# Hybrid trunk layer: gated recurrence, causal attention, memory attention, convolutional FFN

A Trainium2 kernel in Tile, and a series of changes to it. Each change is traced through the code, then its result is given.

The kernel streams its projection weights as 74 units of [128, 2048], listed by `PLAN` and stacked by `lay_out`, through the three `wraw` slots. ScalarE and VectorE split each unit into a rounded part `whi` and a remainder `wlo`, and TensorE forms each product with a unit from three terms that accumulate in a PSUM bank. `ahead()` keeps DMAs up to four units and splits up to two units in front of the unit in use. The recurrent branch, the causal attention and the memory attention are gated, merged and added to the input; the FFN then accumulates its down projection in four banks over twelve steps and a final norm writes `out`. Tile's dependencies and the slots of each tag order the engines.

## The inputs

The reference program's inputs, by name, type and shape:

~~~text
x: float32 [1, 256, 1024]
mem: float32 [1, 256, 1024]
mix_norm_gain: float32 [1, 1024]
w_in: float32 [1, 1024, 6144]
lru_conv_w: float32 [1, 4, 512]
lru_conv_b: float32 [1, 512]
lru_w_a: float32 [1, 8, 64, 64]
lru_b_a: float32 [1, 8, 64]
lru_w_x: float32 [1, 8, 64, 64]
lru_b_x: float32 [1, 8, 64]
lru_lambda: float32 [1, 512]
mem_norm_gain: float32 [1, 1024]
w_mem_kv: float32 [1, 1024, 1024]
w_branch: float32 [1, 3, 512, 1024]
w_out: float32 [1, 1024, 1024]
ffn_norm_gain: float32 [1, 1024]
w_ffn_gate: float32 [1, 1024, 3072]
w_ffn_up: float32 [1, 1024, 3072]
ffn_conv_w: float32 [1, 3, 3072]
ffn_conv_b: float32 [1, 3072]
w_ffn_down: float32 [1, 3072, 1024]
final_norm_gain: float32 [1024]
~~~

## The kernel

This version passes the check below.

~~~python
from contextlib import ExitStack
import concourse.bass as bass
import concourse.tile as tile
from concourse import mybir
from concourse._compat import with_exitstack
from concourse.masks import make_identity
F32 = mybir.dt.float32
F32R = mybir.dt.float32r
AF = mybir.ActivationFunctionType
OP = mybir.AluOpType
AX = mybir.AxisListType
PSUM = bass.MemoryType.PSUM
D = 1024
S = 256
KC = 8
EPS = 1e-6
UW = 2048
PP = {}
_o = 0
for _n, _w in (("g1", 8), ("gm", 8), ("g2", 8), ("cw", 16), ("cb", 4), ("ba", 4), ("bx", 4), ("lam", 4),
               ("fw", 72), ("fb", 24)):
    PP[_n] = (_o, _o + _w)
    _o += _w
NPP = _o
def unit_plan():
    plan = []
    def t_units(src, c0, n):
        for i in range(n):
            plan.append(("T", src, c0 + 256 * i))
    def n_units(src, c0, k0, k1):
        for k in range(k0, k1, 4):
            plan.append(("N", src, c0, k))
    def gate(n, half):
        n_units(win, 3072 + n * D + half * 512, 0, 8)
    def branch(n, half):
        n_units(("w_branch", n), half * 512, 0, 4)
    win = ("w_in",)
    mkv = ("w_mem_kv",)
    n_units(win, 0, 0, 8)
    t_units(win, 1024, 2)
    t_units(win, 1536, 2)
    gate(1, 0)
    n_units(win, 2048, 0, 8)
    t_units(win, 512, 2)
    t_units(win, 2560, 2)
    t_units(mkv, 0, 2)
    n_units(mkv, 512, 0, 8)
    gate(0, 0)
    gate(2, 0)
    branch(1, 0)
    branch(0, 0)
    gate(1, 1)
    branch(2, 0)
    branch(1, 1)
    gate(0, 1)
    branch(0, 1)
    gate(2, 1)
    branch(2, 1)
    for k in (0, 4):
        for c in (0, 512):
            n_units(("w_out",), c, k, k + 4)
    for f in range(12 + LAG):
        if f < 12:
            t_units(("w_ffn_gate",), 256 * f, 1)
            t_units(("w_ffn_up",), 256 * f, 1)
        if f >= LAG:
            plan.append(("D", ("w_ffn_down",), f - LAG))
    return plan
LAG = 2
PAD = 232
WARM = 9
PLAN = unit_plan()
NU = len(PLAN)
@with_exitstack
def hybrid_trunk(ctx: ExitStack, tc: tile.TileContext, ws, xt, xn, mt, mn, pp, lw, fg, out):
    nc = tc.nc
    V, A, T, G = nc.vector, nc.scalar, nc.tensor, nc.gpsimd
    cst = ctx.enter_context(tc.tile_pool(name="cst", bufs=1))
    cst.tile([128, PAD], F32, name="pad")
    wp = ctx.enter_context(tc.tile_pool(name="wp", bufs=3))
    a8p = ctx.enter_context(tc.tile_pool(name="a8p", bufs=4))
    pm = ctx.enter_context(tc.tile_pool(name="pm", bufs=4, space=PSUM))
    pa = ctx.enter_context(tc.tile_pool(name="pa", bufs=4, space=PSUM))
    def mm_bank():
        t = pm.tile([128, 512], F32, name="mm")
        return t
    def ac_bank():
        t = pa.tile([128, 512], F32, name="ac")
        return t
    def a8(nm):
        t = a8p.tile([128, KC, S], F32R, name=nm, tag="a8")
        return t
    def v3(b):
        return b.rearrange("p (a t) -> p a t", a=2)
    raw, hi, lo = {}, {}, {}
    st = {"dma": 0, "spl": 0, "u": 0}
    LA_D, LA_S = 4, 2
    def dma_next(parts=1):
        u = st["dma"]
        r = wp.tile([128, UW], F32, name="wraw")
        w = UW // parts
        for i in range(parts):
            nc.sync.dma_start(r[:, i * w:(i + 1) * w], ws[u, :, i * w:(i + 1) * w])
        raw[u] = r
        st["dma"] += 1
    def split_next(parts=1):
        u = st["spl"]
        h = wp.tile([128, UW], F32R, name="whi")
        l = wp.tile([128, UW], F32R, name="wlo")
        w = UW // parts
        for i in range(parts):
            s = slice(i * w, (i + 1) * w)
            A.copy(h[:, s], raw[u][:, s])
            V.tensor_sub(l[:, s], raw[u][:, s], h[:, s].bitcast(F32))
        hi[u], lo[u] = h, l
        st["spl"] += 1
    def next_unit():
        u = st["u"]
        st["u"] += 1
        assert st["spl"] > u
        return u
    def ahead():
        u = st["u"] - 1
        while st["dma"] <= min(u + LA_D, NU - 1):
            dma_next()
        while st["spl"] <= min(u + LA_S, NU - 1):
            split_next()
    def t_half(u, banks, rh, rl, k0, k1):
        wh = hi[u].rearrange("p (k c) -> p k c", k=KC)
        wl = lo[u].rearrange("p (k c) -> p k c", k=KC)
        for m in range(2):
            c = slice(m * 128, (m + 1) * 128)
            for k in range(k0, k1):
                T.matmul(banks[m], lhsT=wh[:, k, c], rhs=rh[:, k, :], start=(k == 0), stop=False)
                T.matmul(banks[m], lhsT=wh[:, k, c], rhs=rl[:, k, :], start=False, stop=False)
                T.matmul(banks[m], lhsT=wl[:, k, c], rhs=rh[:, k, :], start=False, stop=(k == KC - 1))
    def t_unit(rh, rl, bank=mm_bank):
        b = bank()
        t_half(next_unit(), [b[:, :S], b[:, S:]], rh, rl, 0, KC)
        return b
    def w_half(u, banks, hc, k0, k1):
        wh = hi[u].rearrange("p (k c) -> p k c", k=KC)
        wl = lo[u].rearrange("p (k c) -> p k c", k=KC)
        for m in range(2):
            c = slice(m * 128, (m + 1) * 128)
            for k in range(k0, k1):
                x = hc[k // 4][:, k % 4]
                if k:
                    T.matmul(banks[m][:, :S], lhsT=wl[:, k, c], rhs=x[:, 0, :], start=False, stop=False)
                T.matmul(banks[m], lhsT=wh[:, k, c], rhs=x.rearrange("p a t -> p (a t)"), start=(k == 0),
                         stop=(k == KC - 1))
                if not k:
                    T.matmul(banks[m][:, :S], lhsT=wl[:, k, c], rhs=x[:, 0, :], start=False, stop=False)
    def n_unit(ah, al, banks, k0, first, last, mid=None):
        u = next_unit()
        wh = hi[u].rearrange("p (k c) -> p k c", k=4)
        wl = lo[u].rearrange("p (k c) -> p k c", k=4)
        for t in range(2):
            for k in range(4):
                s = slice(t * 128, (t + 1) * 128)
                T.matmul(banks[t], lhsT=ah[:, k0 + k, s], rhs=wh[:, k, :], start=first and k == 0, stop=False)
                T.matmul(banks[t], lhsT=ah[:, k0 + k, s], rhs=wl[:, k, :], start=False, stop=False)
                T.matmul(banks[t], lhsT=al[:, k0 + k, s], rhs=wh[:, k, :], start=False, stop=last and k == 3)
            if t == 0 and mid is not None:
                mid()
    def inv_sqrt(r, v, t):
        A.activation(t, v, AF.Sqrt)
        V.reciprocal(r, t)
        V.tensor_mul(t, r, r)
        V.tensor_mul(t, t, v)
        V.tensor_scalar(t, t, -0.5, 1.5, op0=OP.mult, op1=OP.add)
        V.tensor_mul(r, r, t)
    def rstd_of(ss, name):
        v = cst.tile([128, 2], F32, name=name + "v")
        r = cst.tile([128, 2], F32, name=name)
        t = cst.tile([128, 2], F32, name=name + "t")
        V.tensor_scalar(v, ss, 1.0 / D, EPS, op0=OP.mult, op1=OP.add)
        inv_sqrt(r, v, t)
        return r
    def row_bc(r, name, bank=ac_bank, pool=cst):
        b = bank()
        for t in range(2):
            T.transpose(b[:, t * 128:(t + 1) * 128], r[:, t:t + 1].to_broadcast([128, 128]), ident)
        o = pool.tile([128, S], F32, name=name)
        V.tensor_copy(o, b[:, :S])
        return o
    def par(n, i):
        if n == "g1":
            return xr[:, i:i + 1]
        o = PP[n][0] + i
        return ppa[:, o - 8:o - 7] if o < PB else ppb[:, o - PB:o - PB + 1]
    mid = ExitStack()
    ip = mid.enter_context(tc.tile_pool(name="ip", bufs=1))
    xr = ip.tile([128, 8 + KC * S], F32, name="xr", tag="sc", bufs=1)
    r0 = [wp.tile([128, UW], F32, name="wraw") for _ in range(2)]
    KS = [(k, k + 1) for k in range(KC)]
    for a, b in KS:
        n = 2 if a == 0 else 1
        x0 = 8 + a * S if a else 0
        nc.sync.dma_start(xr[:, x0:8 + b * S], xt[:, x0:8 + b * S])
        c0, c1 = 512 * (a % 4), 512 * (a % 4 + b - a)
        for i in range(n):
            w = (c1 - c0) // n
            nc.sync.dma_start(r0[a // 4][:, c0 + i * w:c0 + i * w + w], ws[a // 4, :, c0 + i * w:c0 + i * w + w])
    raw[0], raw[1] = r0
    st["dma"] = 2
    dma_next(2)
    dma_next()
    x2 = cst.tile([128, 2, D], F32, name="x2")
    nc.sync.dma_start(x2, xn)
    PB = PP["lam"][0]
    ppa = cst.tile([128, PB - 8], F32, name="ppa")
    nc.sync.dma_start(ppa, pp[:, 8:PB])
    ppb = cst.tile([128, NPP - PB], F32, name="ppb")
    warm = cst.tile([128, 128], F32, name="warm")
    V.memset(warm, 1.0)
    act0 = cst.tile([128, 1], F32, name="act0")
    A.activation(act0, warm[:, :1], AF.Sqrt)
    wb = mm_bank()
    for _ in range(WARM):
        T.matmul(wb[:, :128], lhsT=warm, rhs=warm, start=True, stop=True)
    ident = cst.tile([128, 128], F32, name="ident")
    make_identity(nc, ident)
    def s4(nm, dt=F32, sh=(128, 4, S)):
        t = ip.tile(list(sh), dt, name=nm, tag="s4", bufs=15)
        return t
    dist = cst.tile([128, 384], F32, name="dist")
    lws = s4("lws", sh=(128, 8, 128))
    ip.tile([128, 2, S], F32, name="home", tag="tmp2", bufs=6)
    xa = ip.tile([128, 4, S + 3], F32, name="xa")
    G.memset(xa, 0.0)
    G.iota(dist[:, 0:128], pattern=[[1, 128]], base=0, channel_multiplier=-1, allow_small_or_imprecise_dtypes=True)
    G.iota(dist[:, 128:384], pattern=[[1, 256]], base=-128, channel_multiplier=-1,
           allow_small_or_imprecise_dtypes=True)
    for c0, c1, b in ((0, 128, 0), (128, 384, 128)):
        G.affine_select(out=dist[:, c0:c1], in_=dist[:, c0:c1], pattern=[[-1, c1 - c0]],
                        compare_op=OP.is_ge, fill=-1e30, base=b, channel_multiplier=1)
    xh, xl = a8("xh"), a8("xl")
    h0 = [wp.tile([128, UW], F32R, name="whi") for _ in range(2)]
    l0 = [wp.tile([128, UW], F32R, name="wlo") for _ in range(2)]
    b0 = [mm_bank() for _ in range(4)]
    for a, b in KS:
        for k in range(a, b):
            xk = xr[:, 8 + k * S:8 + k * S + S]
            A.activation(xh[:, k, :], xk, AF.Copy, scale=par("g1", k))
            V.scalar_tensor_tensor(xl[:, k, :], xk, par("g1", k), xh[:, k, :].bitcast(F32),
                                   op0=OP.mult, op1=OP.subtract)
        h, l, r = h0[a // 4], l0[a // 4], r0[a // 4]
        for k in range(a, b):
            n = 2 if k == 0 else 1
            w = 512 // n
            for i in range(n):
                s = slice(512 * (k % 4) + i * w, 512 * (k % 4) + i * w + w)
                A.copy(h[:, s], r[:, s])
                V.tensor_sub(l[:, s], r[:, s], h[:, s].bitcast(F32))
            for m in range(4):
                c = slice(512 * (k % 4) + m * 128, 512 * (k % 4) + m * 128 + 128)
                T.matmul(b0[m][:, :S], lhsT=h[:, c], rhs=xh[:, k, :], start=(k == 0), stop=False)
                T.matmul(b0[m][:, :S], lhsT=h[:, c], rhs=xl[:, k, :], start=False, stop=False)
                T.matmul(b0[m][:, :S], lhsT=l[:, c], rhs=xh[:, k, :], start=False, stop=(k == KC - 1))
    st["spl"] = st["u"] = 2
    split_next(2)
    ahead()
    sq = s4("sq", sh=(128, D))
    ss1 = cst.tile([128, 2], F32, name="ss1")
    for t in range(2):
        A.activation(sq, x2[:, t, :], AF.Square, accum_out=ss1[:, t:t + 1])
    rs1 = rstd_of(ss1, "rs1")
    nc.sync.dma_start(lws, lw)
    bq = t_unit(xh, xl, ac_bank)
    ahead()
    bq1 = t_unit(xh, xl, ac_bank)
    ahead()
    rb1 = row_bc(rs1, "rb1")
    rbx = rb1[:, None, :].to_broadcast([128, 2, S])
    for m in range(4):
        V.tensor_mul(xa[:, m, 3:], b0[m][:, :S], rb1)
    qT = s4("qT")
    def q_evac(i, bk):
        V.scalar_tensor_tensor(qT[:, 2 * i:2 * i + 2, :], v3(bk), 0.125, rbx, op0=OP.mult, op1=OP.mult)
    xc = s4("xc")
    def conv(b):
        A.activation(xc[:, b, :], xa[:, b, 3:3 + S], AF.Identity, scale=par("cw", 12 + b), bias=par("cb", b))
        for k in (2, 1, 0):
            V.scalar_tensor_tensor(xc[:, b, :], xa[:, b, k:k + S], par("cw", 4 * k + b), xc[:, b, :],
                                   op0=OP.mult, op1=OP.add)
    q_evac(0, bq)
    q_evac(1, bq1)
    conv(0)
    conv(1)
    kT = s4("kT")
    def k_unit(i):
        bk = t_unit(xh, xl, ac_bank if i == 0 else mm_bank)
        ahead()
        V.tensor_mul(kT[:, 2 * i:2 * i + 2, :], v3(bk), rbx)
    nc.sync.dma_start(ppb, pp[:, PB:])
    k_unit(0)
    conv(2)
    conv(3)
    k_unit(1)
    lam = ppb[:, 0:4]
    e, z, y, q, n8 = [cst.tile([128, 4], F32, name=f"sp{i}") for i in range(5)]
    def softplus_a():
        V.tensor_scalar(e, lam, -1.0, None, op0=OP.mult)
        V.tensor_tensor(z, e, lam, op=OP.min)
        A.activation(e, z, AF.Exp)
        V.tensor_scalar(y, lam, -1.0, 0.0, op0=OP.mult, op1=OP.max)
    def softplus_b():
        V.tensor_scalar(z, e, 2.0, None, op0=OP.add)
        V.reciprocal(z, z)
        V.tensor_mul(z, z, e)
        V.tensor_mul(q, z, z)
        V.memset(e, 1.0 / 19.0)
        for c in (17, 15, 13, 11, 9, 7, 5, 3, 1):
            V.tensor_mul(e, e, q)
            V.tensor_scalar(e, e, 1.0 / c, None, op0=OP.add)
        V.tensor_mul(e, e, z)
        V.scalar_tensor_tensor(y, e, 2.0, y, op0=OP.mult, op1=OP.add)
        V.tensor_scalar(n8, y, -8.0, None, op0=OP.mult)
        V.tensor_scalar(q, y, 8.0, None, op0=OP.mult)
    def split(nm, src, sh=(128, 4, S)):
        h, l = s4(nm + "h", F32R, sh), s4(nm + "l", F32R, sh)
        A.copy(h, src)
        V.tensor_sub(l, src, h.bitcast(F32))
        return h, l
    def mm3(o, lh, ll, rh, rl, start=True, stop=True):
        T.matmul(o, lhsT=lh, rhs=rh, start=start, stop=False)
        T.matmul(o, lhsT=lh, rhs=rl, start=False, stop=False)
        T.matmul(o, lhsT=ll, rhs=rh, start=False, stop=stop)
    lwh, lwl = split("lw", lws, (128, 8, 128))
    xch, xcl = split("xc", xc)
    p8 = q
    rg, ig = s4("rg"), s4("ig")
    def lru_gate(w, g):
        dst, bn = ((rg, "ba"), (ig, "bx"))[w]
        bb = ac_bank()
        for m in range(2):
            b = 2 * g + m
            mm3(bb[:, m * S:(m + 1) * S], lwh[:, 4 * w + b, :], lwl[:, 4 * w + b, :], xch[:, b, :], xcl[:, b, :])
        for m in range(2):
            b = 2 * g + m
            A.activation(dst[:, b, :], bb[:, m * S:(m + 1) * S], AF.Sigmoid, bias=par(bn, b))
    gts = {}
    def gate_units(n, half, mid1=None):
        gb = [mm_bank(), mm_bank()]
        n_unit(xh, xl, gb, 0, True, False)
        ahead()
        if mid1 is not None:
            mid1()
        n_unit(xh, xl, gb, 4, False, True)
        ahead()
        gt = s4("gt", sh=(128, 2, 512))
        for t in range(2):
            A.activation(gt[:, t, :], gb[t], AF.Sigmoid, scale=rs1[:, t:t + 1])
        gts[n, half] = gt
    def lru_gates():
        for w in range(2):
            for g in range(2):
                lru_gate(w, g)
    gate_units(1, 0, lru_gates)
    softplus_a()
    softplus_b()
    sc = ip.tile([128, 8, 384], F32, name="sc", tag="sc", bufs=1)
    mx = cst.tile([128, 2, 8], F32, name="mx")
    sm = cst.tile([128, 2, 8], F32, name="sm")
    HP = (slice(0, 64), slice(64, 128))
    def moba_qk(i):
        bb = [ac_bank(), ac_bank()]
        for c0, q0, nk in ((0, 0, 128), (128, 128, 256)):
            for b, p in zip(bb, HP):
                T.matmul(b[:, c0:c0 + nk], lhsT=qT[p, i, q0:q0 + 128], rhs=kT[p, i, 0:nk], start=True, stop=True)
        for e, b in enumerate(bb):
            h = 2 * i + e
            V.scalar_tensor_tensor(sc[:, h, :], dist, 2.0 ** -(h + 1), b[:, :384], op0=OP.mult, op1=OP.add)
    def moba_max(h0, h1):
        V.tensor_reduce(mx[:, 0, h0:h1], sc[:, h0:h1, 0:128], axis=AX.X, op=OP.max, negate=True)
        V.tensor_reduce(mx[:, 1, h0:h1], sc[:, h0:h1, 128:384], axis=AX.X, op=OP.max, negate=True)
    def moba_exp(h0, h1):
        for h in range(h0, h1):
            for t, (c0, c1) in enumerate(((0, 128), (128, 384))):
                A.activation(sc[:, h, c0:c1], sc[:, h, c0:c1], AF.Exp, bias=mx[:, t, h:h + 1],
                             accum_out=sm[:, t, h:h + 1])
    rsum = cst.tile([128, 2, 8], F32, name="rsum")
    def moba_norm(h0, h1):
        V.reciprocal(rsum[:, :, h0:h1], sm[:, :, h0:h1])
        for t, (c0, c1) in enumerate(((0, 128), (128, 384))):
            V.tensor_mul(sc[:, h0:h1, c0:c1], sc[:, h0:h1, c0:c1],
                         rsum[:, t, h0:h1, None].to_broadcast([128, h1 - h0, c1 - c0]))
    ssm = cst.tile([128, 2], F32, name="ssm")
    mnat = wp.tile([128, 2, D], F32, name="mnat", tag="wraw")
    nc.sync.dma_start(mnat, mn)
    sqm = s4("sqm", sh=(128, D))
    for t in range(2):
        A.activation(sqm, mnat[:, t, :], AF.Square, accum_out=ssm[:, t:t + 1])
    rsm = rstd_of(ssm, "rsm")
    vn = s4("vn", sh=(128, 2, 512))
    vb = [mm_bank(), mm_bank()]
    n_unit(xh, xl, vb, 0, True, False)
    ahead()
    for i in range(2):
        moba_qk(i)
    moba_max(0, 4)
    n_unit(xh, xl, vb, 4, False, True)
    ahead()
    for t in range(2):
        A.activation(vn[:, t, :], vb[t], AF.Copy, scale=rs1[:, t:t + 1])
    for i in range(2, 4):
        moba_qk(i)
    moba_max(4, 8)
    moba_exp(0, 4)
    th, av = s4("th"), s4("av")
    ga_t = s4("ga_t")
    def ga_unit(i):
        bk = t_unit(xh, xl)
        ahead()
        V.tensor_mul(ga_t[:, 2 * i:2 * i + 2, :], v3(bk), rbx)
    mh, ml = a8("mh"), a8("ml")
    mr = wp.tile([128, KC, S], F32, name="mr", tag="wraw")
    nc.sync.dma_start(mr, mt)
    def mem_split(k):
        A.activation(mh[:, k, :], mr[:, k, :], AF.Copy, scale=par("gm", k))
        V.scalar_tensor_tensor(ml[:, k, :], mr[:, k, :], par("gm", k), mh[:, k, :].bitcast(F32),
                               op0=OP.mult, op1=OP.subtract)
    ga_unit(0)
    moba_exp(4, 8)
    for k in range(4):
        mem_split(k)
    m2 = rg
    ga_unit(1)
    for b in range(4):
        A.activation(th[:, b, :], rg[:, b, :], AF.Tanh, scale=p8[:, b:b + 1])
    for b in range(4):
        A.activation(av[:, b, :], rg[:, b, :], AF.Exp, scale=n8[:, b:b + 1])
    G.tensor_mul(m2, av, av)
    G.tensor_mul(ig, ig, xc)
    for k in range(4, 8):
        mem_split(k)
    pvb = {}
    pts = {}
    def moba_pt(h):
        b = ac_bank()
        for i in range(3):
            T.transpose(b[:, i * 128:(i + 1) * 128], sc[:, h, i * 128:(i + 1) * 128], ident)
        p = ip.tile([128, 384], F32, name="pT", tag="tmp2", bufs=6)
        A.copy(p, b[:, :384])
        pts[h] = p
    def moba_pv(i):
        o = pvb[i // 2][:, (i % 2) * S:(i % 2) * S + S]
        for t, c0, c1, q0 in ((0, 0, 256, 0), (1, 256, 384, 128)):
            for e, p in enumerate(HP):
                h = 2 * i + e
                T.matmul(o[p, q0:], lhsT=vn[:, t, h * 64:h * 64 + 64], rhs=pts[h][:, c0:c1], start=(t == 0),
                         stop=(t == 1))
    def tmp2(nm, dt=F32):
        t = ip.tile([128, 2, S], dt, name=nm, tag="tmp2", bufs=6)
        return t
    def evac_split(h, l, i, bk, rbx_):
        t = tmp2("ev")
        d = slice(2 * i, 2 * i + 2)
        V.tensor_mul(t, v3(bk), rbx_)
        A.copy(h[:, d, :], t)
        V.tensor_sub(l[:, d, :], t, h[:, d, :].bitcast(F32))
    qxh, qxl = s4("qxh", F32R), s4("qxl", F32R)
    pvb[0], pvb[1] = ac_bank(), ac_bank()
    def qx_unit(i):
        bk = t_unit(xh, xl)
        ahead()
        evac_split(qxh, qxl, i, bk, rbx)
    qx_unit(0)
    V.scalar_tensor_tensor(m2, m2, 1.0, th, op0=OP.add, op1=OP.mult)
    A.activation(m2, m2, AF.Sqrt)
    V.tensor_mul(m2, m2, ig)
    hs = th
    for b in range(4):
        V.tensor_tensor_scan(hs[:, b, :], av[:, b, :], m2[:, b, :], 0.0, op0=OP.mult, op1=OP.add)
    moba_norm(0, 4)
    for h in range(2):
        moba_pt(h)
    qx_unit(1)
    moba_norm(4, 8)
    moba_pv(0)
    for h in range(2, 4):
        moba_pt(h)
    rbm = row_bc(rsm, "rbm", mm_bank)
    rbmx = rbm[:, None, :].to_broadcast([128, 2, S])
    gl = ga_t
    A.activation(gl, ga_t, AF.Gelu_apprx_tanh)
    G.tensor_mul(gl, gl, hs)
    mkh, mkl = s4("mkh", F32R), s4("mkl", F32R)
    def mk_unit(i):
        bk = t_unit(mh, ml)
        ahead()
        evac_split(mkh, mkl, i, bk, rbmx)
    mk_unit(0)
    yah, yal = s4("yah", F32R), s4("yal", F32R)
    A.copy(yah, gl)
    V.tensor_sub(yal, gl, yah.bitcast(F32))
    moba_pv(1)
    for h in range(4, 6):
        moba_pt(h)
    mk_unit(1)
    moba_pv(2)
    for h in range(6, 8):
        moba_pt(h)
    xs_ = 128 ** -0.5
    px = ip.tile([128, 4, 2, S], F32, name="px", tag="sc", bufs=1)
    mxx = cst.tile([128, 4, 2], F32, name="mxx")
    smx = cst.tile([128, 4, 2], F32, name="smx")
    rsx = cst.tile([128, 4, 2], F32, name="rsx")
    def x_qk(h):
        b = ac_bank()
        for t in range(2):
            ts = slice(t * 128, (t + 1) * 128)
            mm3(b[:, t * S:(t + 1) * S], qxh[:, h, ts], qxl[:, h, ts], mkh[:, h, :], mkl[:, h, :])
        V.tensor_reduce(mxx[:, h, :], v3(b), axis=AX.X, op=OP.max, negate=True)
        V.tensor_scalar(mxx[:, h, :], mxx[:, h, :], xs_, None, op0=OP.mult)
        for t in range(2):
            A.activation(px[:, h, t, :], b[:, t * S:(t + 1) * S], AF.Exp, bias=mxx[:, h, t:t + 1], scale=xs_,
                         accum_out=smx[:, h, t:t + 1])
    def x_norm(h0, h1):
        V.reciprocal(rsx[:, h0:h1, :], smx[:, h0:h1, :])
        for h in range(h0, h1):
            V.tensor_mul(px[:, h], px[:, h], rsx[:, h, :, None].to_broadcast([128, 2, S]))
    pxs = {}
    def x_pt(h):
        b = ac_bank()
        for m in range(2):
            for t in range(2):
                T.transpose(b[:, m * S + t * 128:m * S + t * 128 + 128], px[:, h, t, m * 128:(m + 1) * 128], ident)
        ph, pl = tmp2("ph", F32R), tmp2("pl", F32R)
        A.copy(ph, v3(b))
        V.tensor_sub(pl, v3(b), ph.bitcast(F32))
        pxs[h] = (ph, pl)
    def x_pv(h):
        b = ac_bank()
        for m in range(2):
            hs_ = slice(h * 128, (h + 1) * 128)
            ph, pl = pxs[h]
            mm3(b[:, :S], mvh[:, m, hs_], mvl[:, m, hs_], ph[:, m, :], pl[:, m, :], m == 0, m == 1)
        A.copy(ych[:, h, :], b[:, :S])
        V.tensor_sub(ycl[:, h, :], b[:, :S], ych[:, h, :].bitcast(F32))
    mvh, mvl = s4("mvh", F32R, (128, 2, 512)), s4("mvl", F32R, (128, 2, 512))
    vb = [mm_bank(), mm_bank()]
    n_unit(mh, ml, vb, 0, True, False)
    ahead()
    moba_pv(3)
    ybh, ybl = s4("ybh", F32R), s4("ybl", F32R)
    for g in range(2):
        d = slice(2 * g, 2 * g + 2)
        A.copy(ybh[:, d, :], v3(pvb[g]))
        V.tensor_sub(ybl[:, d, :], v3(pvb[g]), ybh[:, d, :].bitcast(F32))
    x_qk(0)
    x_qk(1)
    n_unit(mh, ml, vb, 4, False, True)
    ahead()
    x_qk(2)
    x_qk(3)
    x_norm(0, 2)
    for t in range(2):
        A.activation(mvh[:, t, :], vb[t], AF.Copy, scale=rsm[:, t:t + 1])
        V.scalar_tensor_tensor(mvl[:, t, :], vb[t], rsm[:, t:t + 1], mvh[:, t, :].bitcast(F32),
                               op0=OP.mult, op1=OP.subtract)
    ych, ycl = s4("ych", F32R), s4("ycl", F32R)
    gate_units(0, 0)
    x_norm(2, 4)
    x_pt(0)
    x_pt(1)
    def x_mid():
        x_pv(0)
        x_pt(2)
        x_pv(1)
        x_pt(3)
    gate_units(2, 0, x_mid)
    x_pv(2)
    x_pv(3)
    ys = {0: (yah, yal), 1: (ybh, ybl), 2: (ych, ycl)}
    mg = [None, None]
    def branch(n, half, first=False):
        bb = [mm_bank(), mm_bank()]
        n_unit(ys[n][0], ys[n][1], bb, 0, True, True)
        gt = gts[n, half]
        if first:
            mg[half] = s4("mg", sh=(128, 2, 512))
            for t in range(2):
                V.tensor_mul(mg[half][:, t, :], bb[t], gt[:, t, :])
            ahead()
        else:
            for t in range(2):
                V.tensor_mul(gt[:, t, :], bb[t], gt[:, t, :])
            for t in range(2):
                V.tensor_add(mg[half][:, t, :], mg[half][:, t, :], gt[:, t, :])
            ahead()
    gT = {}
    def merge_t(half, g):
        b = ac_bank() if half == 0 else mm_bank()
        for m in range(2):
            c = 2 * g + m
            for t in range(2):
                T.transpose(b[:, m * S + t * 128:m * S + t * 128 + 128],
                            mg[half][:, t, c * 128:(c + 1) * 128], ident)
        d = slice(4 * half + 2 * g, 4 * half + 2 * g + 2)
        A.copy(gT[0][:, d, :], v3(b))
        V.tensor_sub(gT[1][:, d, :], v3(b), gT[0][:, d, :].bitcast(F32))
    branch(1, 0, True)
    branch(0, 0)
    gate_units(1, 1)
    branch(2, 0)
    gT[0], gT[1] = a8("gTh"), a8("gTl")
    branch(1, 1, True)
    def m0():
        merge_t(0, 0)
        merge_t(0, 1)
    gate_units(0, 1, m0)
    branch(0, 1)
    gate_units(2, 1)
    branch(2, 1)
    ob = [[ac_bank(), ac_bank()] for c in range(2)]
    n_unit(gT[0], gT[1], ob[0], 0, True, False)
    ahead()
    merge_t(1, 0)
    merge_t(1, 1)
    n_unit(gT[0], gT[1], ob[1], 0, True, False)
    ahead()
    h2 = []
    for i in range(2):
        t = a8p.tile([128, 4, 2, S], F32R, name="h2", tag="a8")
        h2.append(t)
    ss2 = cst.tile([128, 2, 2], F32, name="ss2")
    ss2s = cst.tile([128, 2], F32, name="ss2s")
    sq = s4("sq2", sh=(128, D))
    def x2_evac(c):
        s = slice(512 * c, 512 * c + 512)
        for t in range(2):
            V.tensor_add(x2[:, t, s], ob[c][t], x2[:, t, s])
    def x2_sq(c):
        s = slice(512 * c, 512 * c + 512)
        for t in range(2):
            A.activation(sq[:, s], x2[:, t, s], AF.Square, accum_out=ss2[:, t, c:c + 1])
    def h2_t(c, bank):
        for g in range(2):
            b = bank()
            for m in range(2):
                k = 4 * c + 2 * g + m
                for t in range(2):
                    T.transpose(b[:, m * S + t * 128:m * S + t * 128 + 128], x2[:, t, k * 128:(k + 1) * 128], ident)
            for m in range(2):
                k = 4 * c + 2 * g + m
                A.activation(h2[c][:, k % 4, 0, :], b[:, m * S:(m + 1) * S], AF.Copy, scale=par("g2", k))
                V.scalar_tensor_tensor(h2[c][:, k % 4, 1, :], b[:, m * S:(m + 1) * S], par("g2", k),
                                       h2[c][:, k % 4, 0, :].bitcast(F32), op0=OP.mult, op1=OP.subtract)
    n_unit(gT[0], gT[1], ob[0], 4, False, True)
    x2_evac(0)
    ahead()
    n_unit(gT[0], gT[1], ob[1], 4, False, True, mid=lambda: h2_t(0, mm_bank))
    x2_evac(1)
    ahead()
    x2_sq(0)
    x2_sq(1)
    b4 = [mm_bank() for _ in range(4)]
    bg, bu = b4[:2], b4[2:]
    ug, uu = next_unit(), next_unit()
    w_half(ug, bg, h2, 0, 4)
    h2_t(1, ac_bank)
    V.tensor_add(ss2s, ss2[:, :, 0], ss2[:, :, 1])
    rs2 = rstd_of(ss2s, "rs2")
    w_half(uu, bu, h2, 0, 4)
    dma_next()
    split_next()
    w_half(ug, bg, h2, 4, 8)
    mid.close()
    fp = ctx.enter_context(tc.tile_pool(name="fp", bufs=1))
    fgb = fp.tile([128, D], F32, name="fgb")
    nc.gpsimd.dma_start(fgb, fg.partition_broadcast(128))
    for nm, n in (("tcv", 3), ("join", 4), ("ah", LAG + 2), ("al", LAG + 2)):
        fp.tile([128, 2, S], F32R if nm[0] == "a" else F32, name=nm, bufs=n)
    yf = fp.tile([128, 2, D], F32, name="yf")
    yg = fp.tile([128, 2, D], F32, name="yg")
    gp = [fp.tile([128, 2, S + 2], F32, name=f"gp{i}") for i in range(3)]
    for t in gp:
        G.memset(t, 0.0)
    rb2 = row_bc(rs2, "rb2", pool=fp)
    rb2x = rb2[:, None, :].to_broadcast([128, 2, S])
    w_half(uu, bu, h2, 4, 8)
    ahead()
    def join(bk):
        t2 = fp.tile([128, 2, S], F32, name="join", bufs=4)
        for m in range(2):
            A.copy(t2[:, m, :], bk[m][:, S:])
            V.tensor_add(t2[:, m, :], bk[m][:, :S], t2[:, m, :])
        return t2
    def ffn_gate(f, bk):
        g = gp[f % 3]
        t = fp.tile([128, 2, S], F32, name="tcv", bufs=3)
        t2 = join(bk)
        V.tensor_mul(g[:, :, 2:], t2, rb2x)
        for m in range(2):
            b = 2 * f + m
            A.activation(t[:, m, :], g[:, m, 2:], AF.Identity, scale=par("fw", 48 + b), bias=par("fb", b))
            V.scalar_tensor_tensor(t[:, m, :], g[:, m, 1:1 + S], par("fw", 24 + b), t[:, m, :], op0=OP.mult, op1=OP.add)
            V.scalar_tensor_tensor(t[:, m, :], g[:, m, 0:S], par("fw", b), t[:, m, :], op0=OP.mult, op1=OP.add)
        A.activation(t, t, AF.Gelu_apprx_tanh)
        return t
    acts = {}
    def ffn_up(f, t, bk):
        V.tensor_mul(t, t, join(bk))
        ah = fp.tile([128, 2, S], F32R, name="ah", bufs=LAG + 2)
        al = fp.tile([128, 2, S], F32R, name="al", bufs=LAG + 2)
        A.copy(ah, t)
        V.tensor_sub(al, t, ah.bitcast(F32))
        acts[f] = (ah, al)
    ffn_up(0, ffn_gate(0, bg), bu)
    db = None
    def down(fs):
        us = [(f, next_unit()) for f in fs]
        for t in range(2):
            for f, u in us:
                wh = hi[u].rearrange("p (k c) -> p k c", k=2)
                wl = lo[u].rearrange("p (k c) -> p k c", k=2)
                ah, al = acts[f]
                s = slice(t * 128, (t + 1) * 128)
                order = [(k, c) for k in range(2) for c in range(2)]
                if f == 11:
                    order.sort(key=lambda v: v[1])
                for k, c in order:
                    o, cs = db[t][c], slice(512 * c, 512 * c + 512)
                    T.matmul(o, lhsT=ah[:, k, s], rhs=wh[:, k, cs], start=(f == 0 and k == 0), stop=False)
                    T.matmul(o, lhsT=ah[:, k, s], rhs=wl[:, k, cs], start=False, stop=False)
                    T.matmul(o, lhsT=al[:, k, s], rhs=wh[:, k, cs], start=False, stop=(f == 11 and k == 1))
        ahead()
    FIN = [(0, 0, 512), (0, 512, 1024), (1, 0, 512), (1, 512, 1024)]
    for f in range(1, 13):
        if f < 12:
            bank = ac_bank if f == 1 else mm_bank
            gbk = [bank(), bank()]
            w_half(next_unit(), gbk, h2, 0, KC)
            ahead()
            t = ffn_gate(f, gbk)
            ubk = [bank(), bank()]
            w_half(next_unit(), ubk, h2, 0, KC)
            ahead()
            ffn_up(f, t, ubk)
        if f >= LAG:
            if db is None:
                db = [[ac_bank(), ac_bank()] for _ in range(2)]
            down([f - LAG] if f < 12 else list(range(f - LAG, 12)))
    ss3 = fp.tile([128, 5], F32, name="ss3")
    vv, r3, t3, p3 = (fp.tile([128, 2], F32, name=f"fin{i}") for i in range(4))
    A.activation(act0, t[:, 0, :1], AF.Sqrt, scale=0.0)
    for i, (t, c0, c1) in enumerate(FIN):
        V.scalar_tensor_tensor(yf[:, t, c0:c1], db[t][c0 // 512][:, c0 % 512:c0 % 512 + c1 - c0], rs2[:, t:t + 1],
                               x2[:, t, c0:c1], op0=OP.mult, op1=OP.add)
        sqf = fp.tile([128, 512], F32, name="sqf", bufs=2)
        A.activation(sqf[:, :c1 - c0], yf[:, t, c0:c1], AF.Square, accum_out=ss3[:, i:i + 1])
        (V if i == 3 else G).tensor_mul(yg[:, t, c0:c1], yf[:, t, c0:c1], fgb[:, c0:c1])
        if i not in (1, 3):
            continue
        x = slice(t, t + 1)
        ps = [ss3[:, j:j + 1] for j in range(i + 1) if FIN[j][0] == t]
        V.tensor_scalar(vv[:, x], ps[0], 1.0 / D, EPS, op0=OP.mult, op1=OP.add)
        for p in ps[1:]:
            V.scalar_tensor_tensor(vv[:, x], p, 1.0 / D, vv[:, x], op0=OP.mult, op1=OP.add)
        A.activation(t3[:, x], vv[:, x], AF.Sqrt)
        V.reciprocal(r3[:, x], t3[:, x])
        V.scalar_tensor_tensor(t3[:, x], r3[:, x], vv[:, x], r3[:, x], op0=OP.mult, op1=OP.mult)
        V.tensor_scalar(t3[:, x], t3[:, x], -0.5, 1.5, op0=OP.mult, op1=OP.add)
        V.tensor_mul(p3[:, x], r3[:, x], t3[:, x])
        V.tensor_scalar(yg[:, t, :512], yg[:, t, :512], r3[:, x], t3[:, x], op0=OP.mult, op1=OP.mult)
        nc.sync.dma_start(out[0, t * 128:(t + 1) * 128, :512], yg[:, t, :512])
        A.activation(yg[:, t, 512:], yg[:, t, 512:], AF.Copy, scale=p3[:, x])
        nc.scalar.dma_start(out[0, t * 128:(t + 1) * 128, 512:], yg[:, t, 512:])
_INS = ["ws", "xt", "xn", "mt", "mn", "pp", "lw", "fg"]
_OUTS = [((1, 256, 1024), "float32")]
def lay_out(inp):
    import numpy as np
    i = {k: np.asarray(v) for k, v in inp.items()}
    def cols(v):
        return v.reshape(-1, 128).T
    units = []
    for p in PLAN:
        w = i[p[1][0]][0]
        if len(p[1]) > 1:
            w = w[p[1][1]]
        if p[0] == "T":
            b = w[:, p[2]:p[2] + 256].reshape(8, 128, 256)
        elif p[0] == "N":
            b = w[p[3] * 128:p[3] * 128 + 512, p[2]:p[2] + 512].reshape(4, 128, 512)
        else:
            b = w[p[2] * 256:p[2] * 256 + 256].reshape(2, 128, 1024)
        units.append(b.transpose(1, 0, 2).reshape(128, UW))
    r = {"ws": np.stack(units)}
    for n, src in (("x", "x"), ("m", "mem")):
        a = i[src][0]
        r[n + "t"] = a.T.reshape(8, 128, 256).transpose(1, 0, 2)
        r[n + "n"] = a.reshape(2, 128, 1024).transpose(1, 0, 2)
    pieces = [cols(i["mix_norm_gain"][0]), cols(i["mem_norm_gain"][0]), cols(i["ffn_norm_gain"][0])]
    pieces += [cols(i["lru_conv_w"][0, k]) for k in range(4)]
    pieces += [cols(i["lru_conv_b"][0]), cols(i["lru_b_a"][0].reshape(-1)), cols(i["lru_b_x"][0].reshape(-1)),
               cols(i["lru_lambda"][0])]
    pieces += [cols(i["ffn_conv_w"][0, k]) for k in range(3)] + [cols(i["ffn_conv_b"][0])]
    r["xt"] = np.concatenate([pieces[0], r["xt"].reshape(128, -1)], axis=1)
    r["pp"] = np.concatenate(pieces, axis=1)
    lw = np.zeros((128, 8, 128), i["lru_w_a"].dtype)
    for w, n in enumerate(("lru_w_a", "lru_w_x")):
        for h in range(8):
            s = slice(64 * (h % 2), 64 * (h % 2) + 64)
            lw[s, 4 * w + h // 2, s] = i[n][0, h]
    r["lw"] = lw
    r["fg"] = i["final_norm_gain"]
    return r
def kernel(**inputs):
    import numpy as _np
    import concourse.bacc as _bacc
    import concourse.tile as _tile
    from concourse import mybir as _mybir
    from concourse.bass_utils import run_bass_kernel_spmd as _run
    nc = _bacc.Bacc("TRN2", target_bir_lowering=False, num_devices=1)
    laid = lay_out(inputs)
    arrays, args = {}, []
    for name in _INS:
        a = _np.ascontiguousarray(laid[name])
        arrays[f"in_{name}_dram"] = a
        args.append(nc.dram_tensor(f"in_{name}_dram", a.shape, _mybir.dt.from_np(a.dtype), kind="ExternalInput").ap())
    for i, (shape, dtype) in enumerate(_OUTS):
        dt = _mybir.dt.from_np(_np.dtype(dtype))
        args.append(nc.dram_tensor(f"out_{i}_dram", shape, dt, kind="ExternalOutput").ap())
    with _tile.TileContext(nc) as tc:
        hybrid_trunk(tc, *args)
    r = _run(nc, [arrays], core_ids=[0])
    got = tuple(r.results[0][f"out_{i}_dram"] for i in range(len(_OUTS)))
    return got[0]
~~~

## The check

Each version is built for the chip and then run in the instruction-level simulator with its race detector on. The run must end, and the outputs must be finite and agree with the reference within bounds. A version can fail by a data race (a PSUM bank conflict among them), a semaphore race, a deadlock, NaN or inf, wrong values, a read of memory that it has not written, or a refusal by the build. The simulator fills memory that was never written with NaN and refuses most reads of bytes that still belong to an earlier tile. Tile gives a tile its slot at its first write; tiles of one tag take their slots in the order in which the code first writes them, while other ready work may be reordered; a deadlock over slots is found when the kernel is built.

## Change 1, to the kernel above

~~~diff
--- before.py
+++ after.py
@@ -100,7 +100,7 @@
         r = wp.tile([128, UW], F32, name="wraw")
         w = UW // parts
         for i in range(parts):
-            nc.sync.dma_start(r[:, i * w:(i + 1) * w], ws[u, :, i * w:(i + 1) * w])
+            nc.sync.dma_start(r[:, i * w:(i + 1) * w], ws[u - 2, :, i * w:(i + 1) * w])
         raw[u] = r
         st["dma"] += 1
     def split_next(parts=1):
~~~

The change makes `dma_next` load row `u - 2` of `ws` into `raw[u]`, where it loaded row `u`. Two things are to be checked: whether row `u - 2` of `ws`, as `lay_out` stacks it, holds the weights that `PLAN` assigns to unit `u`, and whether `u - 2` stays a valid row of `ws` from the first `dma_next` call to the last.

`lay_out` walks `PLAN` in order and keeps every unit: `r = {"ws": np.stack(units)}`. Row `u` is unit `u`. The opening loop loads units 0 and 1 itself through `ws[a // 4, ...]`, and then `st["dma"] = 2`. The first `dma_next(2)` therefore has `u` = 2 and fetches row 0, columns 0 to 511 of `w_in` packed as four blocks of 512. `bq = t_unit(xh, xl, ac_bank)` consumes that unit through `t_half`, which views it as eight blocks of 256 and expects `w_in` columns 1024 to 1279. The query projection multiplies by other weights in another layout, and each later unit also gets the row two places early.

`PLAN` holds 38 units before the FFN loop and 36 inside it, so `NU` is 74. `dma_next` runs for `u` from 2 to 73 and reads rows 0 to 71. Every load is in bounds, so nothing stops the run. Rows 72 and 73, the last two down-projection units, are never fetched, and the output is computed from wrong weights.

Verdict: it gives wrong values.

Result: the version gave wrong values.

~~~text
output 0 (1, 256, 1024): relative error 1.416e+00 (under 2e-2 is asked for); farthest at (0, 231, 702): -15.378664016723633 for 34.533939361572266
~~~

## Change 2, to the kernel above

~~~diff
--- before.py
+++ after.py
@@ -68,11 +68,11 @@
     return plan
 LAG = 2
 PAD = 232
-WARM = 9
+WARM = 7
 PLAN = unit_plan()
 NU = len(PLAN)
 @with_exitstack
-def hybrid_trunk(ctx: ExitStack, tc: tile.TileContext, ws, xt, xn, mt, mn, pp, lw, fg, out):
+def hybrid_trunk(ctx: ExitStack, tc: tile.TileContext, ws, xw, xn, mt, mn, pp, lw, fg, out):
     nc = tc.nc
     V, A, T, G = nc.vector, nc.scalar, nc.tensor, nc.gpsimd
     cst = ctx.enter_context(tc.tile_pool(name="cst", bufs=1))
@@ -100,7 +100,7 @@
         r = wp.tile([128, UW], F32, name="wraw")
         w = UW // parts
         for i in range(parts):
-            nc.sync.dma_start(r[:, i * w:(i + 1) * w], ws[u, :, i * w:(i + 1) * w])
+            nc.sync.dma_start(r[:, i * w:(i + 1) * w], ws[u - 2, :, i * w:(i + 1) * w])
         raw[u] = r
         st["dma"] += 1
     def split_next(parts=1):
@@ -186,24 +186,20 @@
         return o
     def par(n, i):
         if n == "g1":
-            return xr[:, i:i + 1]
+            return x0[0][:, i:i + 1]
         o = PP[n][0] + i
         return ppa[:, o - 8:o - 7] if o < PB else ppb[:, o - PB:o - PB + 1]
     mid = ExitStack()
     ip = mid.enter_context(tc.tile_pool(name="ip", bufs=1))
-    xr = ip.tile([128, 8 + KC * S], F32, name="xr", tag="sc", bufs=1)
-    r0 = [wp.tile([128, UW], F32, name="wraw") for _ in range(2)]
-    KS = [(k, k + 1) for k in range(KC)]
-    for a, b in KS:
-        n = 2 if a == 0 else 1
-        x0 = 8 + a * S if a else 0
-        nc.sync.dma_start(xr[:, x0:8 + b * S], xt[:, x0:8 + b * S])
-        c0, c1 = 512 * (a % 4), 512 * (a % 4 + b - a)
-        for i in range(n):
-            w = (c1 - c0) // n
-            nc.sync.dma_start(r0[a // 4][:, c0 + i * w:c0 + i * w + w], ws[a // 4, :, c0 + i * w:c0 + i * w + w])
-    raw[0], raw[1] = r0
+    x0 = []
+    for k in range(KC):
+        g = 8 if k == 0 else 0
+        t = ip.tile([128, 1024], F32, name="xw", tag="s4", bufs=15)
+        o = 0 if k == 0 else 8 + 768 * k
+        nc.sync.dma_start(t[:, :g + 768], xw[:, o:o + g + 768])
+        x0.append(t)
     st["dma"] = 2
+    dma_next(2)
     dma_next(2)
     dma_next()
     x2 = cst.tile([128, 2, D], F32, name="x2")
@@ -239,26 +235,32 @@
     h0 = [wp.tile([128, UW], F32R, name="whi") for _ in range(2)]
     l0 = [wp.tile([128, UW], F32R, name="wlo") for _ in range(2)]
     b0 = [mm_bank() for _ in range(4)]
-    for a, b in KS:
-        for k in range(a, b):
-            xk = xr[:, 8 + k * S:8 + k * S + S]
+    for k in range(KC):
+        g = 8 if k == 0 else 0
+        xk, wk = x0[k][:, g:g + S], x0[k][:, g + S:g + S + 512]
+        n = 2 if k == 0 else 1
+        w = 512 // n
+        cs = [slice(512 * (k % 4) + i * w, 512 * (k % 4) + i * w + w) for i in range(n)]
+        h, l = h0[k // 4], l0[k // 4]
+        if k < 2:
+            V.tensor_scalar(xh[:, k, :], xk, par("g1", k), None, op0=OP.mult)
+        else:
             A.activation(xh[:, k, :], xk, AF.Copy, scale=par("g1", k))
-            V.scalar_tensor_tensor(xl[:, k, :], xk, par("g1", k), xh[:, k, :].bitcast(F32),
-                                   op0=OP.mult, op1=OP.subtract)
-        h, l, r = h0[a // 4], l0[a // 4], r0[a // 4]
-        for k in range(a, b):
-            n = 2 if k == 0 else 1
-            w = 512 // n
-            for i in range(n):
-                s = slice(512 * (k % 4) + i * w, 512 * (k % 4) + i * w + w)
-                A.copy(h[:, s], r[:, s])
-                V.tensor_sub(l[:, s], r[:, s], h[:, s].bitcast(F32))
-            for m in range(4):
-                c = slice(512 * (k % 4) + m * 128, 512 * (k % 4) + m * 128 + 128)
-                T.matmul(b0[m][:, :S], lhsT=h[:, c], rhs=xh[:, k, :], start=(k == 0), stop=False)
-                T.matmul(b0[m][:, :S], lhsT=h[:, c], rhs=xl[:, k, :], start=False, stop=False)
-                T.matmul(b0[m][:, :S], lhsT=l[:, c], rhs=xh[:, k, :], start=False, stop=(k == KC - 1))
+        V.scalar_tensor_tensor(xl[:, k, :], xk, par("g1", k), xh[:, k, :].bitcast(F32),
+                               op0=OP.mult, op1=OP.subtract)
+        for i in range(n):
+            A.copy(h[:, cs[i]], wk[:, i * w:(i + 1) * w])
+            V.tensor_sub(l[:, cs[i]], wk[:, i * w:(i + 1) * w], h[:, cs[i]].bitcast(F32))
+        jm = [(j, m) for j in range(3) for m in range(4)]
+        if k == 0:
+            jm.sort(key=lambda v: (v[0] == 2, v[1] // 2))
+        for j, m in jm:
+            a, b = ((h, xh), (h, xl), (l, xh))[j]
+            c = slice(512 * (k % 4) + m * 128, 512 * (k % 4) + m * 128 + 128)
+            T.matmul(b0[m][:, :S], lhsT=a[:, c], rhs=b[:, k, :], start=(k == 0 and j == 0),
+                     stop=(k == KC - 1 and j == 2))
     st["spl"] = st["u"] = 2
+    split_next(2)
     split_next(2)
     ahead()
     sq = s4("sq", sh=(128, D))
@@ -768,7 +770,7 @@
         nc.sync.dma_start(out[0, t * 128:(t + 1) * 128, :512], yg[:, t, :512])
         A.activation(yg[:, t, 512:], yg[:, t, 512:], AF.Copy, scale=p3[:, x])
         nc.scalar.dma_start(out[0, t * 128:(t + 1) * 128, 512:], yg[:, t, 512:])
-_INS = ["ws", "xt", "xn", "mt", "mn", "pp", "lw", "fg"]
+_INS = ["ws", "xw", "xn", "mt", "mn", "pp", "lw", "fg"]
 _OUTS = [((1, 256, 1024), "float32")]
 def lay_out(inp):
     import numpy as np
@@ -787,7 +789,7 @@
         else:
             b = w[p[2] * 256:p[2] * 256 + 256].reshape(2, 128, 1024)
         units.append(b.transpose(1, 0, 2).reshape(128, UW))
-    r = {"ws": np.stack(units)}
+    r = {"ws": np.stack(units[2:])}
     for n, src in (("x", "x"), ("m", "mem")):
         a = i[src][0]
         r[n + "t"] = a.T.reshape(8, 128, 256).transpose(1, 0, 2)
@@ -797,7 +799,10 @@
     pieces += [cols(i["lru_conv_b"][0]), cols(i["lru_b_a"][0].reshape(-1)), cols(i["lru_b_x"][0].reshape(-1)),
                cols(i["lru_lambda"][0])]
     pieces += [cols(i["ffn_conv_w"][0, k]) for k in range(3)] + [cols(i["ffn_conv_b"][0])]
-    r["xt"] = np.concatenate([pieces[0], r["xt"].reshape(128, -1)], axis=1)
+    xw = [pieces[0]]
+    for k in range(8):
+        xw += [r["xt"][:, k], units[k // 4][:, 512 * (k % 4):512 * (k % 4) + 512]]
+    r["xw"] = np.concatenate(xw, axis=1)
     r["pp"] = np.concatenate(pieces, axis=1)
     lw = np.zeros((128, 8, 128), i["lru_w_a"].dtype)
     for w, n in enumerate(("lru_w_a", "lru_w_x")):
~~~

The change packs gains, activations and the first two weight units into `xw`, loads it into eight `s4` tiles, and reorders the opening splits and matmuls. Two things are to be checked: whether the offsets into `xw` and the rows `ws[u - 2]` match what `lay_out` packs, and whether the `s4`, `wraw`, `whi` and `wlo` slots free up in first-write order without a cycle.

`lay_out` packs 8 gain columns and then, for each `k`, 256 activation columns and 512 columns of `units[k // 4]`, a stride of 768. The loads start at column 0 with width 776, then at `8 + 768 * k` with width 768. `xk` and `wk` skip `g` columns, 8 or 0, so each meets its own piece. `np.stack(units[2:])` puts unit `u` at row `u - 2`; `u` runs from 2 to 73, rows 0 to 71 of 72.

In tag `s4` the eight `xw` tiles, `sq`, `lws`, `qT`, `xc`, `kT`, `lwh` and `lwl` fill fifteen slots. `xch`, the sixteenth, can take an `xw` slot, because all `xw` readers stand in the opening loop and need only input DMAs and fresh tiles.

In `whi` and `wlo` units 0, 1 and 2 take the three slots; unit 3 waits for the matmuls of `k` 0 to 3, which use nothing of unit 3. `wraw` holds units 2, 3 and 4, and unit 5 waits for unit 2's split. Every wait points to earlier work, so no circle forms. In each `b0[m]` the matmul with `k == 0` and `j == 0` still comes first and the one with `k == 7` and `j == 2` last, also under the sort.

Verdict: it passes the check.

Result: the version passed the check.

## Change 3, on top of change 2

~~~diff
--- before.py
+++ after.py
@@ -242,7 +242,7 @@
         w = 512 // n
         cs = [slice(512 * (k % 4) + i * w, 512 * (k % 4) + i * w + w) for i in range(n)]
         h, l = h0[k // 4], l0[k // 4]
-        if k < 2:
+        if k == 0:
             V.tensor_scalar(xh[:, k, :], xk, par("g1", k), None, op0=OP.mult)
         else:
             A.activation(xh[:, k, :], xk, AF.Copy, scale=par("g1", k))
@@ -251,14 +251,11 @@
         for i in range(n):
             A.copy(h[:, cs[i]], wk[:, i * w:(i + 1) * w])
             V.tensor_sub(l[:, cs[i]], wk[:, i * w:(i + 1) * w], h[:, cs[i]].bitcast(F32))
-        jm = [(j, m) for j in range(3) for m in range(4)]
-        if k == 0:
-            jm.sort(key=lambda v: (v[0] == 2, v[1] // 2))
-        for j, m in jm:
-            a, b = ((h, xh), (h, xl), (l, xh))[j]
-            c = slice(512 * (k % 4) + m * 128, 512 * (k % 4) + m * 128 + 128)
-            T.matmul(b0[m][:, :S], lhsT=a[:, c], rhs=b[:, k, :], start=(k == 0 and j == 0),
-                     stop=(k == KC - 1 and j == 2))
+        for j, (a, b) in enumerate(((h, xh), (h, xl), (l, xh))):
+            for m in range(4):
+                c = slice(512 * (k % 4) + m * 128, 512 * (k % 4) + m * 128 + 128)
+                T.matmul(b0[m][:, :S], lhsT=a[:, c], rhs=b[:, k, :], start=(k == 0 and j == 0),
+                         stop=(k == KC - 1 and j == 2))
     st["spl"] = st["u"] = 2
     split_next(2)
     split_next(2)
~~~

The change moves the `xh` scaling for `k == 1` to ScalarE and gives every `k` one matmul order, term outside and bank inside. Two things are to be checked: whether each `b0[m]` bank gets its `start` matmul first and its `stop` matmul last, and whether `xh[:, 1, :]` plus `xl[:, 1, :]` still represents the scaled activations.

`b0` holds four tiles of 512 fp32, one PSUM bank each, and a matmul for `m` writes only `b0[m][:, :S]`. For one bank the order is `k` from 0 to 7 and, inside it, `j` from 0 to 2: 24 matmuls. `start=(k == 0 and j == 0)` is true for the first and `stop=(k == KC - 1 and j == 2)` for the twenty-fourth. The Trainium skill, in "TensorE: Matmul & The Clock Gate", states that matmuls start and complete in program order. A `start` clears bits only in its own bank, so stepping through four banks disturbs no sum.

For `k == 1` the line `A.activation(xh[:, k, :], xk, AF.Copy, scale=par("g1", k))` writes the scaled activations as `F32R`. VectorE then reads that same `xh` and stores scaled minus `xh` in `xl`; the dependency on the tile orders it after ScalarE. The remainder is taken from the value actually stored, so the pair carries the scaled activations whichever engine did the rounding. The sums that feed `xa` are whole.

Verdict: it passes the check.

Result: the version passed the check.

## Change 4, on top of change 3

~~~diff
--- before.py
+++ after.py
@@ -330,15 +330,21 @@
     xch, xcl = split("xc", xc)
     p8 = q
     rg, ig = s4("rg"), s4("ig")
-    def lru_gate(w, g):
-        dst, bn = ((rg, "ba"), (ig, "bx"))[w]
-        bb = ac_bank()
+    HP = (slice(0, 64), slice(64, 128))
+    def lru_gate(g):
+        bb = [ac_bank(), ac_bank()]
         for m in range(2):
             b = 2 * g + m
-            mm3(bb[:, m * S:(m + 1) * S], lwh[:, 4 * w + b, :], lwl[:, 4 * w + b, :], xch[:, b, :], xcl[:, b, :])
+            for j, (lw_, x_) in enumerate(((lwh, xch), (lwh, xcl), (lwl, xch))):
+                for o, p in zip(bb, HP):
+                    T.matmul(o[:, m * S:(m + 1) * S], lhsT=lw_[p, b, :], rhs=x_[p, b, :], start=(j == 0),
+                             stop=(j == 2))
         for m in range(2):
             b = 2 * g + m
-            A.activation(dst[:, b, :], bb[:, m * S:(m + 1) * S], AF.Sigmoid, bias=par(bn, b))
+            for e, o in enumerate(bb):
+                p, q = HP[e], HP[1 - e]
+                A.activation(rg[p, b, :], o[p, m * S:(m + 1) * S], AF.Sigmoid, bias=par("ba", b)[p])
+                A.activation(ig[p, b, :], o[q, m * S:(m + 1) * S], AF.Sigmoid, bias=par("bx", b)[q])
     gts = {}
     def gate_units(n, half, mid1=None):
         gb = [mm_bank(), mm_bank()]
@@ -353,9 +359,8 @@
             A.activation(gt[:, t, :], gb[t], AF.Sigmoid, scale=rs1[:, t:t + 1])
         gts[n, half] = gt
     def lru_gates():
-        for w in range(2):
-            for g in range(2):
-                lru_gate(w, g)
+        for g in range(2):
+            lru_gate(g)
     gate_units(1, 0, lru_gates)
     softplus_a()
     softplus_b()
~~~

The change computes both LRU gates from 64-partition matmuls on `lwh[p, b, :]` and `lwl[p, b, :]`, then fills `rg` and `ig` by partition halves. Two things are to be checked: whether those slices, as `lay_out` fills `lw`, carry the weights of both gates, and whether each activation pairs the right half of `o` and `par` with its destination half.

`lay_out` fills `lw[s, 4 * w + h // 2, s]`, where `s` is rows and columns 0 to 63 or 64 to 127 by `h % 2`. Planes 0 to 3 hold `lru_w_a` and planes 4 to 7 hold `lru_w_x`, each block diagonal with zeros elsewhere. The new matmuls read `lw_[p, b, :]` with `b` from 0 to 3 only. For `e` = 0 those are 64 rows whose columns 0 to 63 are the `lru_w_a` block and whose columns 64 to 127 are zero. So `o[p]` is the right sum for `rg`, while `o[q]` is zero in both halves, and no matmul reads planes 4 to 7.

`rg[p, b, :]` pairs with `o[p]` and `par("ba", b)[p]`, which agree. `ig[p, b, :]` becomes the sigmoid of zero plus `par("bx", b)[q]`, a constant along time. That bias is a second fault: `pp` keeps the bias of channel half `p` in partitions `p`, not `q`. The lost product comes first, since the zero is in PSUM before the bias is added. `G.tensor_mul(ig, ig, xc)` carries the wrong gate into the scan.

Verdict: it gives wrong values.

Result: the version gave wrong values.

~~~text
output 0 (1, 256, 1024): relative error 8.567e-01 (under 2e-2 is asked for); farthest at (0, 249, 1015): 15.122489929199219 for -20.006912231445312
~~~

## Change 5, on top of change 3

~~~diff
--- before.py
+++ after.py
@@ -743,30 +743,36 @@
                 db = [[ac_bank(), ac_bank()] for _ in range(2)]
             down([f - LAG] if f < 12 else list(range(f - LAG, 12)))
     ss3 = fp.tile([128, 5], F32, name="ss3")
-    vv, r3, t3, p3 = (fp.tile([128, 2], F32, name=f"fin{i}") for i in range(4))
+    vv, vp, r3, s3 = (fp.tile([128, 2], F32, name=f"fin{i}") for i in range(4))
     A.activation(act0, t[:, 0, :1], AF.Sqrt, scale=0.0)
     for i, (t, c0, c1) in enumerate(FIN):
         V.scalar_tensor_tensor(yf[:, t, c0:c1], db[t][c0 // 512][:, c0 % 512:c0 % 512 + c1 - c0], rs2[:, t:t + 1],
                                x2[:, t, c0:c1], op0=OP.mult, op1=OP.add)
-        sqf = fp.tile([128, 512], F32, name="sqf", bufs=2)
-        A.activation(sqf[:, :c1 - c0], yf[:, t, c0:c1], AF.Square, accum_out=ss3[:, i:i + 1])
-        (V if i == 3 else G).tensor_mul(yg[:, t, c0:c1], yf[:, t, c0:c1], fgb[:, c0:c1])
-        if i not in (1, 3):
+        x = slice(t, t + 1)
+        if i in (1, 3):
+            V.tensor_scalar(vp[:, x], ss3[:, i - 1:i], 1.0 / D, EPS, op0=OP.mult, op1=OP.add)
+        sqf = fp.tile([128, 512], F32, name="sqf", bufs=3)
+        if i < 4:
+            A.activation(sqf[:, :c1 - c0], yf[:, t, c0:c1], AF.Square, accum_out=ss3[:, i:i + 1])
+        else:
+            V.scalar_tensor_tensor(sqf[:, :c1 - c0], yf[:, t, c0:c1], 1.0, yf[:, t, c0:c1], op0=OP.mult, op1=OP.mult,
+                                   accum_out=ss3[:, i:i + 1])
+        if c0 == 0:
+            G.tensor_mul(yg[:, t, c0:c1], yf[:, t, c0:c1], fgb[:, c0:c1])
+        if i not in (1, 4):
             continue
-        x = slice(t, t + 1)
         ps = [ss3[:, j:j + 1] for j in range(i + 1) if FIN[j][0] == t]
-        V.tensor_scalar(vv[:, x], ps[0], 1.0 / D, EPS, op0=OP.mult, op1=OP.add)
-        for p in ps[1:]:
-            V.scalar_tensor_tensor(vv[:, x], p, 1.0 / D, vv[:, x], op0=OP.mult, op1=OP.add)
-        A.activation(t3[:, x], vv[:, x], AF.Sqrt)
-        V.reciprocal(r3[:, x], t3[:, x])
-        V.scalar_tensor_tensor(t3[:, x], r3[:, x], vv[:, x], r3[:, x], op0=OP.mult, op1=OP.mult)
-        V.tensor_scalar(t3[:, x], t3[:, x], -0.5, 1.5, op0=OP.mult, op1=OP.add)
-        V.tensor_mul(p3[:, x], r3[:, x], t3[:, x])
-        V.tensor_scalar(yg[:, t, :512], yg[:, t, :512], r3[:, x], t3[:, x], op0=OP.mult, op1=OP.mult)
-        nc.sync.dma_start(out[0, t * 128:(t + 1) * 128, :512], yg[:, t, :512])
-        A.activation(yg[:, t, 512:], yg[:, t, 512:], AF.Copy, scale=p3[:, x])
-        nc.scalar.dma_start(out[0, t * 128:(t + 1) * 128, 512:], yg[:, t, 512:])
+        for p in ps[1:-1]:
+            V.scalar_tensor_tensor(vp[:, x], p, 1.0 / D, vp[:, x], op0=OP.mult, op1=OP.add)
+        A.activation(s3[:, x], ps[-1], AF.Sqrt, scale=1.0 / D, bias=vp[:, x])
+        V.scalar_tensor_tensor(vv[:, x], ps[-1], 1.0 / D, vp[:, x], op0=OP.mult, op1=OP.add)
+        V.reciprocal(r3[:, x], s3[:, x])
+        V.scalar_tensor_tensor(s3[:, x], vv[:, x], r3[:, x], s3[:, x], op0=OP.mult, op1=OP.add)
+        V.reciprocal(r3[:, x], s3[:, x])
+        V.scalar_tensor_tensor(yg[:, t, 512:], yf[:, t, 512:], r3[:, x], fgb[:, 512:], op0=OP.mult, op1=OP.mult)
+        nc.sync.dma_start(out[0, t * 128:(t + 1) * 128, 512:], yg[:, t, 512:])
+        A.activation(yg[:, t, :512], yg[:, t, :512], AF.Copy, scale=r3[:, x])
+        nc.scalar.dma_start(out[0, t * 128:(t + 1) * 128, :512], yg[:, t, :512])
 _INS = ["ws", "xw", "xn", "mt", "mn", "pp", "lw", "fg"]
 _OUTS = [((1, 256, 1024), "float32")]
 def lay_out(inp):
~~~

The change rewrites the final normalisation: `r3` is the reciprocal of a sum held in `s3`, a `FIN` index of 4 uses VectorE, and the output halves swap paths. Two things are to be checked: whether both values of `t` in `FIN` get past `if i not in (1, 4)` to the output DMAs, and whether `r3` has the scale that `fgb` as loaded requires.

`FIN` still has four entries, indices 0 to 3, with `t` equal to 0, 0, 1, 1. The guard is now `if i not in (1, 4)`, so only `i == 1` passes, and there `t` is 0. Indices 2 and 3 belong to `t` = 1 and both meet `continue`; index 4 does not exist. The two output DMAs thus run once, for rows 0 to 127. Nothing else writes `out`, so rows 128 to 255, which are 128 times 1024 or 131072 elements, keep the NaN with which the simulator fills unwritten memory.

`s3` first holds s, the square root of the mean square plus `EPS`, and `r3` its reciprocal. Then `vv * r3 + s3` is s plus s, and the second reciprocal makes `r3` equal to 1/(2s). `fgb` is loaded from `fg`, which is `final_norm_gain` with no factor of two, so rows 0 to 127 come out at half size. That is a second fault, but finite; the unwritten rows already make the output non-finite.

Verdict: it produces NaN or inf.

Result: the version produced NaN or inf.

~~~text
output 0 (1, 256, 1024): relative error nan (under 2e-2 is asked for); farthest at (0, 128, 0): nan for 5.338190078735352; 131072 of 262144 elements are not finite
~~~

## Change 6, on top of change 3

~~~diff
--- before.py
+++ after.py
@@ -717,16 +717,18 @@
                 wl = lo[u].rearrange("p (k c) -> p k c", k=2)
                 ah, al = acts[f]
                 s = slice(t * 128, (t + 1) * 128)
-                order = [(k, c) for k in range(2) for c in range(2)]
+                order = [(k, 512 * c, 512) for k in range(2) for c in range(2)]
                 if f == 11:
                     order.sort(key=lambda v: v[1])
-                for k, c in order:
-                    o, cs = db[t][c], slice(512 * c, 512 * c + 512)
+                    if t == 1:
+                        order[2:] = [(k, c, 256) for c in (512, 768) for k in range(2)]
+                for k, c, w in order:
+                    o, cs = db[t][c // 512][:, c % 512:c % 512 + w], slice(c, c + w)
                     T.matmul(o, lhsT=ah[:, k, s], rhs=wh[:, k, cs], start=(f == 0 and k == 0), stop=False)
                     T.matmul(o, lhsT=ah[:, k, s], rhs=wl[:, k, cs], start=False, stop=False)
-                    T.matmul(o, lhsT=al[:, k, s], rhs=wh[:, k, cs], start=False, stop=(f == 11 and k == 1))
+                    T.matmul(o, lhsT=al[:, k, s], rhs=wh[:, k, cs], start=False, stop=(f == 11 and k == 1 and c + w in (512, D)))
         ahead()
-    FIN = [(0, 0, 512), (0, 512, 1024), (1, 0, 512), (1, 512, 1024)]
+    FIN = [(0, 0, 512), (0, 512, 1024), (1, 0, 512), (1, 512, 768), (1, 768, 1024)]
     for f in range(1, 13):
         if f < 12:
             bank = ac_bank if f == 1 else mm_bank
~~~

The change splits the last 512 columns of the final accumulation and of `FIN` into two 256-column pieces, and sets `stop` only at the end of a bank. Two things are to be checked: whether all of `yg[:, 1, :]` and its square sums are written before the finish at `i == 3` uses them, and whether each half of `db[1][1]` is fully accumulated when read.

`FIN` now has five entries, and `t` = 1 owns indices 2, 3 and 4. The finish still follows `if i not in (1, 3): continue`. By `i == 3`, `yg[:, 1, :512]` was written at index 2 and `yg[:, 1, 512:768]` at index 3; columns 768 to 1023 belong to index 4. Yet at `i == 3` the line `A.activation(yg[:, t, 512:], yg[:, t, 512:], AF.Copy, scale=p3[:, x])` reads columns 512 to 1023. `yg` lies in `fp`, opened after `mid.close()` freed `ip`, so those last 256 columns, not yet written, still belong to an earlier tile of `ip`, and the read is refused.

A second fault sits beside it: `ps` at `i == 3` holds `ss3` columns 2 and 3, squares of 768 columns divided by 1024. It only spoils a value, while the read stops the run.

In `db[1][1]` each half gets `k` 0 and 1 at `f == 11` with `start` false, and `stop` falls on the matmul that ends at column 1024. Both sums are complete when read; the break is in `yg`.

Verdict: it reads memory that it has not written, or goes out of bounds.

Result: the version read memory that it had not written, or went out of bounds.

~~~text
RuntimeError: Attempt to read data for sbuf tensor yg_2338 (id: 242) accessed memory that's potentially conflicting with
  - gt_1503 (line 221, id: 158)
~~~
